# Hybrid layer: adaptive norm, gated convolution, bidirectional recurrence, windowed attention, output projection

A Trainium2 kernel in Tile, and a series of changes to it. Each change is traced through the code, then its result is given.

The kernel splits each fp32 tile of `w_in`, `w_pw` and `w_out` into a high and a low F32R part on ScalarE and VectorE and feeds the products to TensorE, one step of at most two K tiles at a time. Phase one walks thirteen blocks of K tiles; for each of ten column chunks it carries partial sums between PSUM banks of tag "g" (five slots) and SBUF pages in `acc`. Modulation columns are built alongside, either by matmuls that end in `adas` or by vector accumulation in `gboth`, and are then transposed and reduced. Side work runs as Python generators that `run_threads` advances at each tick, so they fix the order in which instructions are issued. Tile derives the waits between engines from that order and gives each tile its slot at its first write.

## The inputs

The reference program's inputs, by name, type and shape:

~~~text
x: float32 [1, 256, 4096]
c: float32 [1, 4096]
ctx: float32 [1, 256, 4096]
c_ctx: float32 [4096]
w_ada: float32 [1, 4096, 12288]
b_ada: float32 [1, 12288]
norm_g: float32 [1, 4096]
w_in: float32 [1, 4096, 13312]
conv_w: float32 [1, 31, 1024]
conv_b: float32 [1, 1024]
ln_g: float32 [1, 1024]
ln_b: float32 [1, 1024]
w_pw: float32 [1, 1024, 1024]
b_pw: float32 [1, 1024]
rconv_w: float32 [1, 2, 4, 1024]
rconv_b: float32 [1, 2, 1024]
w_r: float32 [1, 2, 8, 128, 128]
b_r: float32 [1, 2, 1024]
w_i: float32 [1, 2, 8, 128, 128]
b_i: float32 [1, 2, 1024]
lam: float32 [1, 2, 1024]
rpb: float32 [1, 16, 15, 31]
w_out: float32 [1, 4096, 4096]
final_g: float32 [4096]
~~~

## The kernel

This version passes the check below. Parts that the changes do not touch are left out, as marked.

~~~python
from contextlib import ExitStack
import numpy as np
import concourse.bass as bass
import concourse.tile as tile
from concourse import mybir
from concourse.masks import make_identity
from concourse._compat import with_exitstack
F32 = mybir.dt.float32
F32R = mybir.dt.float32r
AF = mybir.ActivationFunctionType
ALU = mybir.AluOpType
AX = mybir.AxisListType
PSUM = bass.MemoryType.PSUM
P = 128
D = 4096
KT = D // P
T = 256
EPS = 1e-6
SCALE = P ** -0.5
C_VAL, C_GLU, C_AG, C_RX, C_RG, C_Q, C_K, C_V, C_CG = (
    0, 1024, 2048, 3072, 4096, 5120, 7168, 9216, 11264)
BLOCKS = [1, 1, 2, 2, 2, 3, 3, 3, 3, 3, 3, 3, 3]
MODS = [(1, 1, 0), (2, 2, 0), (4, 2, 0), (6, 2, 0), (8, 4, 0), (12, 4, 0), (16, 4, 1), (20, 4, 1), (24, 4, 1),
        (28, 4, 1)]
NPG, NWD, NRAW, NHI = 69, 6, 6, 3
HELD = 12
AHEAD = 4
MM, LO, HI, PAGE = 0.227, 1.25, 1.07, 0.7
CAP = 2.5
@with_exitstack
def tile_hybrid_layer(ctx: ExitStack, tc: tile.TileContext, x, c, cctx_tok, c_ctx, w_ada, b_ada,
                      norm_g, w_in, conv_w, conv_b, ln_g, ln_b, w_pw, b_pw, rconv_w, rconv_b,
                      w_r, b_r, w_i, b_i, lam, rpb, w_out, final_g, masks, out):
    nc = tc.nc
    cp = ctx.enter_context(tc.tile_pool(name="cp", bufs=1))
    wp = ctx.enter_context(tc.tile_pool(name="wp", bufs=2))
    sp = ctx.enter_context(tc.tile_pool(name="sp", bufs=6))
    pg = ctx.enter_context(tc.tile_pool(name="pg", bufs=NPG))
    pp = ctx.enter_context(tc.tile_pool(name="pp", bufs=1, space=PSUM))
    uid = [0]
    def page(shape, dt=F32, name="pg"):
        uid[0] += 1
        return pg.tile(shape, dt, name=f"{name}_{uid[0]}", tag="pg", bufs=NPG)
    def wide(shape, dt=F32, name="wide"):
        uid[0] += 1
        return pg.tile(shape, dt, name=f"{name}_{uid[0]}", tag="wide", bufs=NWD)
    wides = [0]
    def pair(name):
        if wides[0] < NWD:
            wides[0] += 1
            t = wide([P, 2, 512], name=name)
            return [t[:, 0], t[:, 1]], 1
        return [page([P, 512], name=name) for _ in range(2)], 0
    def unpair(p):
        wides[0] -= p[1]
    def bank(name, tag="aux"):
        uid[0] += 1
        return pp.tile([P, 512], F32, name=f"{name}_{uid[0]}", tag=tag, bufs=5 if tag == "g" else 3)
    def small(n, name):
        uid[0] += 1
        return sp.tile([P, n], F32, name=f"{name}_{uid[0]}", tag="small", bufs=8)
    def raw_tile(shape):
        uid[0] += 1
        return wp.tile(shape, F32, name=f"raw_{uid[0]}", tag="raw", bufs=NRAW)
# ... lines 65 to 68 left out
    V, A, S, G = nc.vector, nc.scalar, nc.sync, nc.gpsimd
# ... lines 70 to 73 left out
        def __init__(self, gen, rank):
            self.gen, self.rank, self.at, self.done, self.engine = gen, rank, -1, False, "v"
    def spawn(gen, rank=5):
        th = Thread(gen, rank)
        threads.append(th)
        threads.sort(key=lambda t: t.rank)
        return th
    def advance(th, forced=False):
        while forced or clock[th.engine] > (clock["reserve"] if th.rank > 3 else 0):
            try:
                r = next(th.gen)
            except StopIteration:
                th.done = True
                threads.remove(th)
                return
            if r is None:
                th.at = clock["tick"] + 1
                th.engine = "v" if clock["v"] > clock["a"] else "a"
                return
            clock["v"] -= r[0]
            clock["a"] -= r[1]
            th.engine = "v" if r[0] > r[1] else "a"
    def run_threads():
        for th in list(threads):
            if th.at <= clock["tick"]:
                advance(th, th.rank == 0)
    def drain(*ths):
        for _ in range(2000):
            if all(t.done for t in ths):
                return
            for t in list(threads):
                if not t.done and (t in ths or t.rank == 0 or clock["aux"] > 0):
                    advance(t, True)
            clock["tick"] += 1
        raise RuntimeError("a thread waits for ever")
    def take(n):
        while clock["aux"] + n > clock["limit"]:
            yield None
        clock["aux"] += n
    def give(n):
        clock["aux"] -= n
    with tc.manual_schedule():
        ident = cp.tile([P, P], F32, name="ident")
        make_identity(nc, ident)
        cols = cp.tile([P, 5, P], F32, name="cols")
        where = {}
        q128 = lambda v: v.rearrange("(r q) -> r q", q=P)
        cw_rows = conv_w[0].rearrange("k (t q) -> (k t) q", q=P)
        groups = [
# ... lines 123 to 131 left out
        ]
        def load_rows(gi):
            t = page([P, P], name="rows")
            r = 0
            for name, ap in groups[gi]:
                n = ap.shape[0]
                A.dma_start(t[r:r + n], ap)
                where[name] = (gi, r)
                r += n
            return t, r
        def rows_to_cols(gi, t, r):
            ps = bank("psc")
            tr(ps[:, :r], t[:r], ident[:r, :r])
            V.tensor_copy(cols[:, gi, :r], ps[:, :r])
        def group_thread():
            for gi in (2, 3, 4):
                t, r = load_rows(gi)
                yield None
                yield None
                yield None
                yield from take(1)
                ps = bank("psc")
                tr(ps[:, :r], t[:r], ident[:r, :r])
# ... lines 155 to 160 left out
        def col(name, i, n=1):
            gi, r = where[name]
            return cols[:, gi, r + i:r + i + n]
        r0 = load_rows(0)
        r1 = load_rows(1)
        mask = cp.tile([P, 2, 64], F32, name="mask")
# ... lines 167 to 175 left out
        for cc in range(8):
            for tt in range(4):
                xp[tt, cc] = page([P, 512], name="xp")
                S.dma_start(xp[tt, cc], toks[tt][:, cc * 512:(cc + 1) * 512])
            raw = raw_tile([P, 8, P])
            c0 = D if cc < 4 else 0
            S.dma_start(raw, wada[:, 8 * (cc % 4):8 * (cc % 4) + 8, c0:c0 + P])
            first.append(raw)
        rows_to_cols(0, *r0)
        rows_to_cols(1, *r1)
        warm = cp.tile([P, 1], F32, name="warm")
        A.activation(warm, ident[:, 0:1], AF.Exp)
        scol = cp.tile([P, 64], F32, name="scol")
# ... lines 189 to 198 left out
        ones = cp.tile([P, 1], F32, name="ones")
        G.memset(ones, 1.0)
        tiny = cp.tile([P, 1], F32, name="tiny")
        G.memset(tiny, 1e-30)
        modG = cp.tile([P, KT, 2], F32, name="modG")
        modS = cp.tile([P, KT, 2], F32, name="modS")
        gcol = cp.tile([P, KT], F32, name="gcol")
        gboth = cp.tile([P, 2, 512], F32, name="gboth")
        def mod_columns(part, k0, s, sums):
            dst = (modG if part == 0 else modS)[:, k0:k0 + s, :]
            ba = col("b_ada", (KT if part == 0 else 0) + k0, s)[:, :, None].to_broadcast([P, s, 2])
            V.tensor_add(dst, sums[:, :s], ba)
            if part == 0:
                V.scalar_tensor_tensor(dst, dst, 1.0, col("norm_g", k0, s)[:, :, None].to_broadcast([P, s, 2]),
                                       ALU.add, ALU.mult)
        def mod_matmuls(ps, raw, k, n, W):
            for j in range(n):
                q = (k + j) % 4
                mm(ps[32 * q:32 * q + 32, :W], cpad[(k + j) // 16][:, (k + j) % 16, :], raw[:, j, :],
                   start=(k + j < 4), stop=(k + j >= KT - 4))
        def mod_finish(part, k0, s, ps):
            V.tensor_copy(adas[:, :s * P], ps[:, :s * P])
            give(1)
            yield 0.6 * s / 4 + .1, 0
            yield None
            yield from take(1)
            pm = bank("psm")
            for i in range(s):
                tr(pm[:, i * P:(i + 1) * P], adas[:, i * P:(i + 1) * P], ident)
            yield None
            sums = small(8, "sums").rearrange("p (k o) -> p k o", o=2)
            V.reduce_sum(sums[:, :s], pm[:, :s * P].rearrange("p (k q o) -> p k o q", q=4, o=32)[:, :, 0:2], axis=AX.X)
            mod_columns(part, k0, s, sums)
            give(1)
            yield 0.5, 0
        def mod_finish_vector(k0, s):
            sums = small(8, "sums").rearrange("p (k o) -> p k o", o=2)
            yield None
            yield None
            for b in range(2):
                yield None
                yield from take(1)
                pm = bank("psm")
                for i in range(s):
                    tr(pm[:, i * P:(i + 1) * P], gboth[:, b, i * P:(i + 1) * P], ident)
                yield None
                V.reduce_sum(sums[:, :s, b:b + 1], pm[:, :s * P].rearrange("p (k n) -> p k n", n=P), axis=AX.X)
                give(1)
                yield 0.7, 0
            mod_columns(1, k0, s, sums)
            yield 0.2, 0
        def now(gen):
            for _ in gen:
                pass
        ss = cp.tile([P, 4, 8], F32, name="ss")
        X = {}
        st0 = {}
        for cc in range(8):
# ... lines 257 to 259 left out
            for j in range(4):
                ps = bank("pst", "g")
                for tt in range(4):
                    tr(ps[:, tt * P:(tt + 1) * P], xp[tt, cc][:, j * P:(j + 1) * P], ident)
                pst.append(ps)
            if cc % 4 == 0:
                st0[cc // 4] = bank("psa")
# ... lines 267 to 273 left out
        def rsqrt(y, v, t):
            A.activation(y, v, AF.Sqrt)
            V.reciprocal(y, y)
            V.tensor_mul(t, y, y)
            V.tensor_mul(t, t, v)
            V.tensor_scalar(t, t, -0.5, 1.5, ALU.mult, ALU.add)
            V.tensor_mul(y, y, t)
        rst = cp.tile([P, 4], F32, name="rst")
# ... lines 282 to 288 left out
        R = page([P, 512], name="R")
# ... lines 290 to 310 left out
        def keep_h(ks):
            for k in ks:
                LH[k] = page([P, 2, T], F32R, name="lh")
                A.copy(LH[k], H4[k][:, :, 1].bitcast(F32))
                yield 0, 0.6
        acc = {}
        class Chunk:
            def __init__(self, name, view, ks, c0, kind, ops=None, fresh=True, before=None, after=None, mid=None):
                self.name, self.view, self.ks, self.c0, self.kind, self.ops = name, view, ks, c0, kind, ops
                self.fresh, self.before, self.after, self.mid = fresh, before, after, mid
                self.nb = 4 if kind == "both" else 2
                self.banks = [None] * self.nb
                self.pre = set()
            def steps(self):
                return [Step(self, self.ks[i:i + 2]) for i in range(0, len(self.ks), 2)]
        class Step:
            def __init__(self, ch, kp):
                self.ch, self.kp = ch, kp
                self.us = len(kp) * 3 * (0.48 if ch.kind == "cm" else MM * ch.nb)
                self.loads, self.mods, self.vecs = [], [], []
            def load(self):
                n = len(self.kp)
                self.raw = raw_tile([P, 2, 512])
                S.dma_start(self.raw[:, :n], self.ch.view[:, self.kp[0]:self.kp[0] + n, self.ch.c0:self.ch.c0 + 512])
            def split_high(self):
                n = len(self.kp)
                uid[0] += 1
                self.hi = wp.tile([P, 2, 512], F32R, name=f"hi_{uid[0]}", tag="hi", bufs=NHI)
                A.copy(self.hi[:, :n], self.raw[:, :n])
            def split_low(self):
                n = len(self.kp)
                uid[0] += 1
                self.lo = wp.tile([P, 2, 512], F32R, name=f"lo_{uid[0]}", tag="lo", bufs=NHI)
                V.tensor_sub(self.lo[:, :n], self.raw[:, :n], self.hi[:, :n].bitcast(F32))
                self.raw = None
# ... lines 346 to 372 left out
        hbi = cp.tile([P, 16], F32, name="hbi")
        hbr = cp.tile([P, 16], F32, name="hbr")
        nbr = cp.tile([P, 16], F32, name="nbr")
        p4 = cp.tile([P, 16], F32, name="p4")
        n4 = cp.tile([P, 16], F32, name="n4")
        hlb = cp.tile([P, 8], F32, name="hlb")
        hpw = cp.tile([P, 8], F32, name="hpw")
# ... lines 380 to 409 left out
        def ybs(n):
            return acc[("r", n // 4), n % 4 // 2 * 2][:, (n % 2) * T:(n % 2) * T + T]
        rec_done = [0, 0]
        def recurrence(d):
            if not rec:
                t = [wide([P, 2, 512], name="rec") for _ in range(3)]
                rec.extend([t[0][:, b], t[1][:, b], t[2][:, b]] for b in range(2))
                rec.extend(page([P, 2, 2, P], name="gw") for _ in range(2))
                wides[0] += 3
                clock["reserve"] = 1.5
                rec.append(page([P, 2, T], name="hold"))
            xc, e, ti = rec[d]
            hold = rec[4]
            xc3 = xc.rearrange("p (s t) -> p s t", s=2)
            tap = lambda j: col("rcw", (d * 4 + j) * 8 + n)
            for n in range(8):
                while n > rec_done[1 - d] + 1:
                    yield None
                Xr = acc[("r", n // 4), n % 4]
                x3 = Xr.rearrange("p (s t) -> p s t", s=2)
                gw = rec[2 + n % 2][:, d]
                G.dma_start(gw[:, 0], w_r[0, d, n])
                G.dma_start(gw[:, 1], w_i[0, d, n])
                ci = 8 * d + n
                A.activation(xc, Xr, AF.Identity, scale=tap(3 if d == 0 else 0), bias=col("rcb", ci))
                yield 0, 0.7
                yield None
                for s in (1, 2, 3):
                    if d == 0:
                        o, i_, w = xc3[:, :, s:], x3[:, :, :T - s], tap(3 - s)
                    else:
                        o, i_, w = xc3[:, :, :T - s], x3[:, :, s:], tap(s)
                    V.scalar_tensor_tensor(o, i_, w, o, ALU.mult, ALU.add)
                    yield 0.75, 0
                yield None
                yield from take(2)
                pr, pi = bank("pr"), bank("pi")
                mm(pr, gw[:, 0], xc, start=True, stop=True)
                mm(pi, gw[:, 1], xc, start=True, stop=True)
                yield None
                yield None
                A.activation(ti, pi, AF.Tanh, bias=hbi[:, ci:ci + 1], scale=0.5)
                give(1)
                A.activation(e, pr, AF.Relu, bias=nbr[:, ci:ci + 1], scale=-1.0)
                yield 0, 1.4
                A.activation(pr, pr, AF.Tanh, bias=hbr[:, ci:ci + 1], scale=0.5)
                A.activation(e, e, AF.Exp, scale=-1.0)
# ... lines 457 to 497 left out
        MIX = {}
        def split_mix(ks, src):
            for i, k in enumerate(ks):
                MIX[k] = page([P, 2, T], F32R, name="mix")
                s = src[:, i * T:(i + 1) * T]
                A.copy(MIX[k][:, 0], s)
                V.tensor_sub(MIX[k][:, 1], s, MIX[k][:, 0].bitcast(F32))
        def turned(tm, i):
            ps = bank("turn")
            for j in range(2):
                for b in range(2):
                    tr(ps[:, j * T + b * P:j * T + b * P + P], tm[b][:, (i + j) * P:(i + j + 1) * P], ident)
            return ps
        def silu2(banks):
            ts = pair("sil")
            for t, b in zip(ts[0], banks):
                A.activation(t, b, AF.Tanh, scale=0.5)
                V.scalar_tensor_tensor(t, t, 1.0, b, ALU.add, ALU.mult)
            return ts
# ... lines 517 to 528 left out
            def bias(h):
                for rl in range(2):
                    G.dma_start(B3[64 * rl:64 * rl + 64],
                                bass.AP(tensor=rpb.tensor, offset=rpb.offset + h * 465 + (5 - rl) * 31 - 48,
                                        ap=[[1, 64], [31, 6], [1, 64]]))
                G.tensor_mul(B3, B3, mask[:, 0:1].to_broadcast([P, 6, 64]))
                G.tensor_add(B3, B3, mask[:, 1:2].to_broadcast([P, 6, 64]))
# ... lines 536 to 601 left out
        def conv_in(g, vals, glu):
# ... lines 603 to 622 left out
            unpair(vals)
        def convs(before):
            for n in range(8):
                while len(before) <= n // 4 or not before[n // 4].done:
# ... lines 627 to 636 left out
        SH = {}
        def conv_ln(before):
            while not all(t.done for t in before):
                yield None
# ... lines 641 to 681 left out
            for m in range(4):
# ... lines 683 to 694 left out
                for j in range(2):
                    SH[2 * m + j] = page([P, 2, T], F32R, name="sh")
                    A.copy(SH[2 * m + j][:, 0], o2[:, j])
                    V.tensor_sub(SH[2 * m + j][:, 1], o2[:, j], SH[2 * m + j][:, 0].bitcast(F32))
                yield 0.9, 0.8
            wides[0] -= 2
        def gate_rec(g, sil, before):
            while not all(t.done for t in before):
                yield None
            yield None
            for i in (0, 2):
                yield from take(1)
                ps = turned(sil[0], i)
                yield None
                n = 4 * g + i
                yb = acc[("r", g), i]
                V.scalar_tensor_tensor(yb, yb, 0.5, ps, ALU.mult, ALU.mult)
                give(1)
# ... lines 713 to 717 left out
        PW = []
        def gate_conv(g, sil):
            yield None
            for i in (0, 2):
                yield from take(1)
                ps = turned(sil[0], i)
                yield None
                pw = PW[2 * g + i // 2]
                V.tensor_mul(pw, pw, ps)
                give(1)
                yield 0.75, 0
                yield None
                split_mix([4 * g + i, 4 * g + i + 1], pw)
                yield 0.9, 0.8
            unpair(sil)
        def spill(ch, key):
            for i, b in enumerate(ch.banks):
                if i in ch.pre:
                    A.copy(acc[key, i], b)
                elif (key, i) not in acc:
                    acc[key, i] = page([P, 512], name="acc")
                    (A.copy if i % 2 else V.tensor_copy)(acc[key, i], b)
                else:
                    V.tensor_add(acc[key, i], acc[key, i], b)
        def preload(ch, key):
            for i in range(ch.nb):
                ch.banks[i] = bank("g" + ch.kind, "g")
                if i in ch.pre:
                    A.copy(ch.banks[i], acc[key, i])
        kinds = [("r", 0), ("k", 0), ("v", 0), ("k", 1), ("v", 1), ("k", 2), ("v", 2), ("k", 3), ("r", 1), ("v", 3)]
        starts = [sum(BLOCKS[:i]) for i in range(len(BLOCKS))]
        plan = []
        begin = {}
        t = 0.0
        for bi, s in enumerate(BLOCKS):
            ks = list(range(starts[bi], starts[bi] + s))
            order = sorted(kinds, key=lambda u: u[0] != "r") if bi + 1 == len(BLOCKS) else kinds
            begin[bi] = t
            for ci, key in enumerate(order):
                kind, i = key
                c0 = {"r": C_RX, "k": C_K, "v": C_V}[kind] + 512 * i
                ch = Chunk(key, win, ks, c0, "tm" if kind == "v" else "both", ctx_ops if kind == "v" else None)
                if bi:
                    ch.pre = {1} if kind == "v" else {1, 2, 3}
                    ch.before = lambda ch=ch, key=key: preload(ch, key)
                ch.after = lambda ch=ch, key=key: spill(ch, key)
                ch.block, ch.place = bi, ci
                for st in ch.steps():
                    st.at = t
                    plan.append(st)
                    t += st.us
        end1 = t
        class Mod:
            def __init__(self, part, k0, s, vec):
                self.part, self.k0, self.s, self.vec = part, k0, s, vec
                self.thread = None
                self.held = []
                bi = max(i for i in range(len(BLOCKS)) if starts[i] <= k0)
                self.due = begin[bi] - (0.5 * (begin[bi] - begin[bi - 1]))
                self.n = 2 if s > 2 else 8 // s
            def items(self):
                return [ModItem(self, k) for k in range(0, KT, self.n)]
            def start(self):
                if not self.vec:
                    self.ps = bank("psa")
        class ModItem:
            def __init__(self, mod, k):
                self.mod, self.k, self.due = mod, k, mod.due
            def load(self):
                m = self.mod
                W = m.s * P
                self.raw = raw_tile([P, m.n, W])
                c0 = (D if m.part == 0 else 0) + m.k0 * P
                S.dma_start(self.raw, wada[:, self.k:self.k + m.n, c0:c0 + W])
            def emit(self):
# ... lines 793 to 805 left out
                else:
                    if self.k == 0:
                        m.ps = bank("psa")
                        clock["aux"] += 1
                    m.held.append(self)
                    if m.n * len(m.held) >= 4:
                        for it in m.held:
                            mod_matmuls(m.ps, it.raw, it.k, m.n, m.s * P)
# ... lines 814 to 817 left out
        mods = []
        for k0, s, vec in MODS:
            mods += [Mod(0, k0, s, False), Mod(1, k0, s, bool(vec))]
        def spread(items, steps, attr):
            credit, i = 0.0, 0
            for st in steps:
                need = 0.0
                for j in range(i, len(items)):
                    need = max(need, (j + 1 - i) / max(items[j].due - st.at, st.us))
                credit += need * st.us
                while i < len(items) and credit >= 1.0:
                    credit -= 1.0
                    getattr(st, attr).append(items[i])
                    i += 1
            for it in items[i:]:
                getattr(steps[-1], attr).append(it)
        spread([it for m in mods if not m.vec for it in m.items()], plan, "mods")
        spread([it for m in mods if m.vec for it in m.items()], [st for st in plan if st.ch.block > 3], "vecs")
        ALLK = list(range(KT))
        plan2 = []
        state = {}
        def chunk2(name, c0, after, view=win, ks=ALLK, kind="tm", ops=lat_ops):
            ch = Chunk(name, view, ks, c0, kind, ops)
            ch.after = lambda: after(ch.banks)
            return ch
        def copies(name, scale=None):
            def f(banks):
                ts = pair(name)
                for t, b in zip(ts[0], banks):
                    if scale is None:
                        A.copy(t, b)
                    else:
                        A.mul(t, b, scale)
                return ts
            return f
        def keep(key, f):
            def g(banks):
                state[key] = f(banks)
            return g
        conv_ins, conv_threads, rec_threads, att_threads, mix_threads = [], [], [], [], {}
        def after_glu(g):
            def f(banks):
                ts = pair("glu")
                for t, b in zip(ts[0], banks):
                    A.activation(t, b, AF.Tanh, scale=0.5)
                conv_ins.append(spawn(conv_in(g, state.pop(("val", g)), ts), 1))
                if g == 0:
                    conv_threads.append(spawn(convs(conv_ins), 4))
                    conv_threads.append(spawn(conv_ln(list(conv_threads)), 4))
            return f
        def after_cg(g):
            def f(banks):
                st = {"v": state.pop(("v", g)), "q": state.pop(("q", g)), "cg": silu2(banks)}
                prev = att_threads[-1:]
                def run():
                    while not all(t.done for t in prev):
                        yield None
                    yield None
                    yield from attention(g, st)
                att_threads.append(spawn(run(), 3))
            return f
        def after_rg(g):
            def f(banks):
                mix_threads["rec", g] = spawn(gate_rec(g, silu2(banks), rec_threads), 1)
            return f
        def after_pw(g):
            def f(banks):
                mix_threads["conv", g] = spawn(gate_conv(g, state.pop(("ag", g))), 1)
                for i, b in enumerate(banks):
                    t = page([P, 512], name="pw")
                    for j in range(2):
                        n = 4 * g + 2 * i + j
                        V.tensor_scalar(t[:, j * T:j * T + T], b[:, j * T:j * T + T], 0.25, hpw[:, n:n + 1],
                                        ALU.mult, ALU.add)
                    PW.append(t)
            return f
        conv_chunks = lambda g: [chunk2("val", C_VAL + 512 * g, keep(("val", g), copies("val", 0.5))),
                                 chunk2("glu", C_GLU + 512 * g, after_glu(g))]
        att_chunks = lambda g: [chunk2("vl", C_V + 512 * g, keep(("v", g), copies("vl"))),
                                chunk2("q", C_Q + 512 * g, keep(("q", g), copies("qt", SCALE))),
                                chunk2("cg", C_CG + 512 * g, after_cg(g))]
        chunks2 = [chunk2("rg", C_RG + 512 * g, after_rg(g)) for g in range(2)]
        chunks2 += att_chunks(0) + conv_chunks(0) + att_chunks(1) + conv_chunks(1) + att_chunks(2) + att_chunks(3)
        chunks2 += [chunk2("ag", C_AG + 512 * g, keep(("ag", g), silu2)) for g in range(2)]
        chunks2 += [chunk2("pw", 512 * g, after_pw(g), wpw, list(range(8)), "cm", lambda k: SH[k]) for g in range(2)]
        chunks2[-2].need = lambda: drain(*conv_threads)
        korder = list(range(16, 32)) + list(range(8, 16)) + list(range(8))
        s2 = cp.tile([P, 2, 8], F32, name="s2")
        Y, XR, FG, GL = {}, {}, {}, {}
        mix_ops = lambda k, b: (MIX[k][:, 0, b * P:(b + 1) * P], MIX[k][:, 1, b * P:(b + 1) * P])
        gates = {}
        def rows_in(oc):
            c0 = oc * 512
            XR[oc] = []
            for tt in range(2):
                t = page([P, 512], name="xr")
                G.dma_start(t, x[0, tt * P:(tt + 1) * P, c0:c0 + 512])
                XR[oc].append(t)
            FG[oc] = page([P, 512], name="fg")
            G.dma_start(FG[oc], final_g[c0:c0 + 512][None, :].to_broadcast([P, 512]))
            GL[oc] = page([P, 512], name="gl")
            while oc // 2 not in gates or not gates[oc // 2].done:
                yield None
            yield from take(1)
            pgl = bank("pgl")
            for j in range(4):
                tr(pgl[:, j * P:(j + 1) * P], gcol[:, 4 * oc + j:4 * oc + j + 1].to_broadcast([P, P]), ident)
            yield None
            A.copy(GL[oc], pgl)
            give(1)
            yield 0, 0.6
        def row(tt, oc, b):
            y = Y[tt, oc] = page([P, 512], name="y")
            xr = XR[oc][tt]
            V.tensor_mul(y, b, GL[oc])
            V.tensor_add(y, y, xr)
            A.activation(xr, y, AF.Square, accum_out=s2[:, tt, oc:oc + 1])
        def gains(oc):
            yield None
            for tt in range(2):
                V.tensor_mul(Y[tt, oc], Y[tt, oc], FG[oc])
                yield 0.7, 0
        row_threads = {}
        def after_out(oc):
            def f(banks):
                for tt in range(2):
                    row(tt, oc, banks[tt])
                spawn(gains(oc), 3)
            return f
        chunks3 = []
        for oc in range(8):
            ch = chunk2("out", 512 * oc, after_out(oc), wout, korder if oc < 7 else korder[:-HELD], "tm", mix_ops)
            ch.oc = oc
            if oc == 7:
                ch.after = None
            chunks3.append(ch)
        t = 0.0
        for ch in chunks2 + chunks3:
            for st in ch.steps():
                st.at = t
                plan2.append(st)
                t += st.us
        class GItem:
            def __init__(self, sg, k, due):
                self.sg, self.k, self.due = sg, k, due
            def load(self):
                self.raw = raw_tile([P, 1024])
                S.dma_start(self.raw, wada[:, self.k, 2 * D + 1024 * self.sg:2 * D + 1024 * self.sg + 1024])
            def emit(self):
                a, s = gboth.rearrange("p a b -> p (a b)"), scol[:, self.k:self.k + 1]
                if self.k == 0:
                    V.tensor_scalar(a, self.raw, s, None, ALU.mult)
                else:
                    V.scalar_tensor_tensor(a, self.raw, s, a, ALU.mult, ALU.add)
                clock["v"] -= 1.22
                if self.k == KT - 1:
                    gates[self.sg] = spawn(self.finish(), 0)
                self.raw = None
            def finish(self):
                yield None
                yield None
                yield from take(1)
                pm = bank("psg")
                a = gboth.rearrange("p a b -> p (a b)")
                for j in range(8):
                    mm(pm[:, j:j + 1], a[:, j * P:(j + 1) * P], ones, start=True, stop=True)
                yield None
                V.tensor_add(gcol[:, 8 * self.sg:8 * self.sg + 8], pm[:, 0:8], col("b_ada", 2 * KT + 8 * self.sg, 8))
                give(1)
                yield 0.1, 0
        at3 = [st.at for st in plan2 if st.ch in chunks3 and st.kp[0] == korder[0]]
        gi = []
        for sg in range(4):
            due = at3[0] * (sg + 1) / 2 - 30 if sg < 2 else at3[2 * sg] + 10
            gi += [GItem(sg, k, due) for k in range(KT)]
        spread(gi, [st for st in plan2 if st.ch not in chunks2[:5]], "vecs")
        steps = plan + plan2
        for i, st in enumerate(steps):
            st.index = i
        loads = []
        for i, st in enumerate(steps):
            loads.append((i - 2, st))
            loads += [(i, it) for it in st.mods + st.vecs]
        loads.sort(key=lambda u: u[0])
        loaded = [0]
        def load_until(i):
            while loaded[0] < len(loads) and loads[loaded[0]][0] <= i:
                loads[loaded[0]][1].load()
                loaded[0] += 1
        def split(i):
            if i < len(steps):
                steps[i].split_high()
        h_threads = {}
        load_until(AHEAD - 1)
        steps[0].split_high()
        now(make_h([0]))
        steps[0].split_low()
        steps[1].split_high()
        steps[1].split_low()
        spawn(group_thread(), 6)
        H_DONE = {0}
        def mods_done(ks):
            return all(m.thread is not None and m.thread.done for m in mods if set(range(m.k0, m.k0 + m.s)) & set(ks))
        def next_h(bi):
            ks = list(range(starts[bi], starts[bi] + BLOCKS[bi]))
            while not mods_done(ks):
                yield None
            yield from make_h(ks)
        def do_step(i):
            st = steps[i]
            ch = st.ch
            head, tail = st.kp[0] == ch.ks[0], st.kp[-1] == ch.ks[-1]
            if head and getattr(ch, "need", None):
                ch.need()
            if ch in chunks3 and ch.oc == 0:
                for k in st.kp:
                    if k >= 16:
                        drain(*att_threads[:(k - 16) // 4 + 1])
                    else:
                        drain(mix_threads["rec" if k >= 8 else "conv", k % 8 // 4])
            if head and ch.block is not None and ch.place == 0:
                if ch.block:
                    drain(h_threads[ch.block])
                if ch.block + 1 < len(BLOCKS):
                    h_threads[ch.block + 1] = spawn(next_h(ch.block + 1), 0)
            if head and ch.block is not None and ch.place == 5:
                spawn(keep_h(ch.ks), 1)
            load_until(i + AHEAD)
            ahead = steps[i + 2] if i + 2 < len(steps) else None
            share = len(ahead.kp) / 2 if ahead else 0.0
            clock["v"] = min(max(clock["v"], -CAP), CAP) - LO * share
            clock["a"] = min(max(clock["a"], -CAP), CAP) - HI * share
            if tail:
                clock["v"] -= PAGE * (ch.nb - len(ch.pre))
                clock["a"] -= PAGE * (1.7 * len(ch.pre) if ch.block else 1)
            if ahead:
                ahead.split_high()
            work = st.mods + st.vecs
            n = len(st.kp)
            for p in range(ch.nb * n):
                b, j = divmod(p, n)
                st.products(b, j)
                us = st.us / (ch.nb * n)
                clock["v"] += us
                clock["a"] += us
                while len(work) * ch.nb * n > (len(st.mods) + len(st.vecs)) * (ch.nb * n - 1 - p):
                    work.pop(0).emit()
                run_threads()
                clock["tick"] += 1
                if p == n - 1 and ahead:
                    ahead.split_low()
            if tail:
                if ch.after is not None:
                    ch.after()
                nxt = steps[i + 1].ch if i + 1 < len(steps) else None
                if nxt is not None and nxt.before is not None:
                    nxt.before()
                if ch.block == len(BLOCKS) - 1 and ch.place == 1:
                    rec_threads.extend(spawn(recurrence(d), 2) for d in range(2))
            if ch in chunks3 and i + 1 < len(steps) and head:
                if ch.oc == 0:
                    row_threads[0] = spawn(rows_in(0), 2)
                if ch.oc + 1 < 8:
                    row_threads[ch.oc + 1] = spawn(rows_in(ch.oc + 1), 2)
        for ch in chunks2 + chunks3:
            ch.block = None
        for i in range(len(steps)):
            ch = steps[i].ch
            if ch in chunks3 and steps[i].kp[-1] == ch.ks[-1] and ch.oc < 7:
                drain(row_threads[ch.oc])
            do_step(i)
        bk = chunks3[-1].banks
        drain(row_threads[7], *threads)
        held = []
        c0 = 7 * 512
        raws = []
        for i in range(KT - HELD, KT, 2):
            kp = korder[i:i + 2]
            raw = raw_tile([P, 2, 512])
            S.dma_start(raw, wout[:, kp[0]:kp[0] + 2, c0:c0 + 512])
            raws.append((kp, raw))
        for kp, raw in raws:
            for j, k in enumerate(kp):
                hi, lo = page([P, 512], F32R, name="hh"), page([P, 512], F32R, name="hl")
                A.copy(hi, raw[:, j])
                V.tensor_sub(lo, raw[:, j], hi.bitcast(F32))
                held.append((k, hi, lo))
        for tt in range(2):
            for k, hi, lo in held:
# ... lines 1107 to 1129 left out
_INS = ["x", "c", "ctx", "c_ctx", "w_ada", "b_ada", "norm_g", "w_in", "conv_w", "conv_b", "ln_g", "ln_b",
        "w_pw", "b_pw", "rconv_w", "rconv_b", "w_r", "b_r", "w_i", "b_i", "lam", "rpb", "w_out", "final_g"]
def _window():
    qc = 63 - np.arange(P) % 64
    start = np.clip(qc - 8, 0, 48)
    kc = np.arange(64)
    inside = (kc[None, :] >= start[:, None]) & (kc[None, :] < start[:, None] + 16)
    return np.stack([inside, np.where(inside, 0.0, -1e30)], axis=1).astype(np.float32)
def kernel(**inputs):
# ... lines 1139 to 1142 left out
    def add(name, a):
        a = np.ascontiguousarray(a)
        arrays[name] = a
        args.append(nc.dram_tensor(name, a.shape, mybir.dt.from_np(a.dtype), kind="ExternalInput").ap())
# ... lines 1147 to 1150 left out
    args.append(nc.dram_tensor("out_0_dram", (1, T, D), F32, kind="ExternalOutput").ap())
# ... lines 1152 to 1156 left out
~~~

## The check

Each version is built for the chip and then run in the instruction-level simulator with its race detector on. The run must end, and the outputs must be finite and agree with the reference within bounds. A version can fail by a data race (a PSUM bank conflict among them), a semaphore race, a deadlock, NaN or inf, wrong values, a read of memory that it has not written, or a refusal by the build. The simulator fills memory that was never written with NaN and refuses most reads of bytes that still belong to an earlier tile. Tile gives a tile its slot at its first write; tiles of one tag take their slots in the order in which the code first writes them, while other ready work may be reordered; a deadlock over slots is found when the kernel is built.

## Change 1, to the kernel above

~~~diff
--- before.py
+++ after.py
@@ -20,7 +20,7 @@
 C_VAL, C_GLU, C_AG, C_RX, C_RG, C_Q, C_K, C_V, C_CG = (
     0, 1024, 2048, 3072, 4096, 5120, 7168, 9216, 11264)
 BLOCKS = [1, 1, 2, 2, 2, 3, 3, 3, 3, 3, 3, 3, 3]
-MODS = [(1, 1, 0), (2, 2, 0), (4, 2, 0), (6, 2, 0), (8, 4, 0), (12, 4, 0), (16, 4, 1), (20, 4, 1), (24, 4, 1),
+MODS = [(1, 1, 0), (2, 2, 0), (4, 2, 0), (6, 2, 0), (8, 4, 0), (12, 4, 1), (16, 4, 0), (20, 4, 1), (24, 4, 1),
         (28, 4, 1)]
 NPG, NWD, NRAW, NHI = 69, 6, 6, 3
 HELD = 12
@@ -106,6 +106,9 @@
                     advance(t, True)
             clock["tick"] += 1
         raise RuntimeError("a thread waits for ever")
+    def pause(n):
+        for _ in range(n):
+            yield None
     def take(n):
         while clock["aux"] + n > clock["limit"]:
             yield None
@@ -220,7 +223,7 @@
             V.tensor_copy(adas[:, :s * P], ps[:, :s * P])
             give(1)
             yield 0.6 * s / 4 + .1, 0
-            yield None
+            yield from pause(6)
             yield from take(1)
             pm = bank("psm")
             for i in range(s):
@@ -233,15 +236,16 @@
             yield 0.5, 0
         def mod_finish_vector(k0, s):
             sums = small(8, "sums").rearrange("p (k o) -> p k o", o=2)
-            yield None
-            yield None
+            yield from pause(6)
+            pms = []
             for b in range(2):
-                yield None
                 yield from take(1)
                 pm = bank("psm")
                 for i in range(s):
                     tr(pm[:, i * P:(i + 1) * P], gboth[:, b, i * P:(i + 1) * P], ident)
-                yield None
+                pms.append(pm)
+            yield None
+            for b, pm in enumerate(pms):
                 V.reduce_sum(sums[:, :s, b:b + 1], pm[:, :s * P].rearrange("p (k n) -> p k n", n=P), axis=AX.X)
                 give(1)
                 yield 0.7, 0
@@ -730,20 +734,19 @@
                 split_mix([4 * g + i, 4 * g + i + 1], pw)
                 yield 0.9, 0.8
             unpair(sil)
-        def spill(ch, key):
-            for i, b in enumerate(ch.banks):
-                if i in ch.pre:
-                    A.copy(acc[key, i], b)
-                elif (key, i) not in acc:
-                    acc[key, i] = page([P, 512], name="acc")
-                    (A.copy if i % 2 else V.tensor_copy)(acc[key, i], b)
-                else:
-                    V.tensor_add(acc[key, i], acc[key, i], b)
-        def preload(ch, key):
-            for i in range(ch.nb):
+        def spill(ch, i):
+            key, b = ch.name, ch.banks[i]
+            if i in ch.pre:
+                A.copy(acc[key, i], b)
+            elif (key, i) not in acc:
+                acc[key, i] = page([P, 512], name="acc")
+                (A.copy if i % 2 else V.tensor_copy)(acc[key, i], b)
+            else:
+                V.tensor_add(acc[key, i], acc[key, i], b)
+        def preload(ch, i):
+            if i < ch.nb and i in ch.pre and ch.banks[i] is None:
                 ch.banks[i] = bank("g" + ch.kind, "g")
-                if i in ch.pre:
-                    A.copy(ch.banks[i], acc[key, i])
+                A.copy(ch.banks[i], acc[ch.name, i])
         kinds = [("r", 0), ("k", 0), ("v", 0), ("k", 1), ("v", 1), ("k", 2), ("v", 2), ("k", 3), ("r", 1), ("v", 3)]
         starts = [sum(BLOCKS[:i]) for i in range(len(BLOCKS))]
         plan = []
@@ -758,9 +761,7 @@
                 c0 = {"r": C_RX, "k": C_K, "v": C_V}[kind] + 512 * i
                 ch = Chunk(key, win, ks, c0, "tm" if kind == "v" else "both", ctx_ops if kind == "v" else None)
                 if bi:
-                    ch.pre = {1} if kind == "v" else {1, 2, 3}
-                    ch.before = lambda ch=ch, key=key: preload(ch, key)
-                ch.after = lambda ch=ch, key=key: spill(ch, key)
+                    ch.pre = {0} if kind == "v" else {0, 1, 2}
                 ch.block, ch.place = bi, ci
                 for st in ch.steps():
                     st.at = t
@@ -773,7 +774,7 @@
                 self.thread = None
                 self.held = []
                 bi = max(i for i in range(len(BLOCKS)) if starts[i] <= k0)
-                self.due = begin[bi] - (0.5 * (begin[bi] - begin[bi - 1]))
+                self.due = begin[bi] - min(25.0, 0.5 * (begin[bi] - begin[bi - 1]))
                 self.n = 2 if s > 2 else 8 // s
             def items(self):
                 return [ModItem(self, k) for k in range(0, KT, self.n)]
@@ -1050,6 +1051,11 @@
             if tail:
                 clock["v"] -= PAGE * (ch.nb - len(ch.pre))
                 clock["a"] -= PAGE * (1.7 * len(ch.pre) if ch.block else 1)
+            nxt = steps[i + 1].ch if tail and i + 1 < len(steps) else None
+            spilled = tail and ch.block is not None
+            if spilled:
+                for b in range(1 if ch.nb == 4 else 2):
+                    preload(nxt, b)
             if ahead:
                 ahead.split_high()
             work = st.mods + st.vecs
@@ -1066,12 +1072,12 @@
                 clock["tick"] += 1
                 if p == n - 1 and ahead:
                     ahead.split_low()
+                if spilled and j == n - 1:
+                    spill(ch, b)
+                    preload(nxt, b + (1 if ch.nb == 4 else 2))
             if tail:
                 if ch.after is not None:
                     ch.after()
-                nxt = steps[i + 1].ch if i + 1 < len(steps) else None
-                if nxt is not None and nxt.before is not None:
-                    nxt.before()
                 if ch.block == len(BLOCKS) - 1 and ch.place == 1:
                     rec_threads.extend(spawn(recurrence(d), 2) for d in range(2))
             if ch in chunks3 and i + 1 < len(steps) and head:
~~~

The change spills and preloads phase-one banks one at a time, moves `ch.pre` to the first banks, swaps two `MODS` flags, caps `due`, and lengthens pauses in the finish threads. Two things are to be checked: whether every bank `preload` fills has a free "g" slot and set written-bits before its products, and whether `adas` and `gboth` stay unwritten until the transposes after `pause(6)` read them.

In a tail step a four-bank chunk holds at most four "g" banks and `preload(nxt, 0)` takes one more, at most the fifth. Each later `preload` follows the `spill` of bank `b`, which releases one. A two-bank chunk plus `nxt` banks 0, 1 and 2 also makes five. The unseeded bank stays `None` until its products, as block 0's banks already did. `acc[ch.name, i]` was spilled one block earlier.

ScalarE copies leave the written-bits alone, the Trainium skill's page "PSUM — Partial Sum Buffer" states. Block 0's unseeded banks passed through all five slots, and their products, like those of later tenants, write the whole bank that `spill` reads. The bits are set, so seeded products accumulate.

The closest `adas` writes are those of the group at 1: the copies fall at ticks 6 and 14, while `pause(6)` places the transposes at tick 12. For `gboth`, the closest pair is the last item of the group at 12 and the first of the group at 20, 8 ticks apart. Both halves are transposed at the sixth.

Verdict: it passes the check.

Result: the version passed the check.

## Change 2, on top of change 1

~~~diff
--- before.py
+++ after.py
@@ -20,7 +20,7 @@
 C_VAL, C_GLU, C_AG, C_RX, C_RG, C_Q, C_K, C_V, C_CG = (
     0, 1024, 2048, 3072, 4096, 5120, 7168, 9216, 11264)
 BLOCKS = [1, 1, 2, 2, 2, 3, 3, 3, 3, 3, 3, 3, 3]
-MODS = [(1, 1, 0), (2, 2, 0), (4, 2, 0), (6, 2, 0), (8, 4, 0), (12, 4, 1), (16, 4, 0), (20, 4, 1), (24, 4, 1),
+MODS = [(1, 1, 0), (2, 2, 0), (4, 2, 0), (6, 2, 0), (8, 4, 0), (12, 4, 0), (16, 4, 1), (20, 4, 1), (24, 4, 1),
         (28, 4, 1)]
 NPG, NWD, NRAW, NHI = 69, 6, 6, 3
 HELD = 12
@@ -445,7 +445,7 @@
                         o, i_, w = xc3[:, :, :T - s], x3[:, :, s:], tap(s)
                     V.scalar_tensor_tensor(o, i_, w, o, ALU.mult, ALU.add)
                     yield 0.75, 0
-                yield None
+                yield from pause(2)
                 yield from take(2)
                 pr, pi = bank("pr"), bank("pi")
                 mm(pr, gw[:, 0], xc, start=True, stop=True)
~~~

The change returns the vector flag in `MODS` from the group at 12 to the group at 16, and makes `recurrence` pause two ticks instead of one before `take(2)`. Two things are to be checked: whether `mod_finish_vector` transposes all of `gboth` before the next vector group's first write, and whether the later `recurrence` steps leave the "pg", "wide" and "aux" slots free of a circular wait.

The vector groups are now 16, 20, 24 and 28, with 16 items each. From block 4 on, 64 items due by `begin[11]` minus 25 set the rate in `spread`. At the first step of block 9 the credit is 0.92 + 0.88 = 1.79, and item 48, the last of the group at 24, lands there. The next step adds 0.43 to the remaining 0.79, so item 49, the first of the group at 28, lands there.

The first of these steps also carries one matmul item. With two pieces over 8 products, the vector item is emitted at `p` = 4, since 8 > 2·3. The next step has 4 products and one piece, emitted at `p` = 0. The two are 4 ticks apart, but `pause(6)` holds the transposes back six. `gboth` is overwritten first. Tile orders accesses as issued, so no race appears, yet `modS` for K tiles 24 to 27 is built from the opening partial sums of the group at 28.

`recurrence` starts only in block 12, so its extra tick neither causes nor mends this; the output values are wrong.

Verdict: it gives wrong values.

Result: the version gave wrong values.

~~~text
output 0 (1, 256, 4096): relative error 6.244e-02 (under 2e-2 is asked for); farthest at (0, 150, 2415): 11.06081485748291 for 4.85745096206665
~~~

## Change 3, on top of change 1

~~~diff
--- before.py
+++ after.py
@@ -243,9 +243,7 @@
                 pm = bank("psm")
                 for i in range(s):
                     tr(pm[:, i * P:(i + 1) * P], gboth[:, b, i * P:(i + 1) * P], ident)
-                pms.append(pm)
-            yield None
-            for b, pm in enumerate(pms):
+                yield None
                 V.reduce_sum(sums[:, :s, b:b + 1], pm[:, :s * P].rearrange("p (k n) -> p k n", n=P), axis=AX.X)
                 give(1)
                 yield 0.7, 0
~~~

The change makes `mod_finish_vector` transpose, reduce and give back one `psm` bank for each half of `gboth` in turn, instead of transposing both halves before the first reduction. Two things are to be checked: whether each `take(1)` is matched by one `give(1)` around its bank's use, and whether the second half of `gboth` is transposed before the next vector group's first item overwrites it.

Each pass of the loop now runs `take(1)`, `bank("psm")`, the transposes, `V.reduce_sum` and `give(1)`: two takes and two gives over the two halves. The reduction is the bank's last reader and is issued before the `give`. The thread claims one "aux" unit at a time where the version it starts from claimed two.

Let the last item of a vector group fall on tick 0. `pause(6)` puts the first half's transposes on tick 6. One `yield None` later, on tick 7, the reduction returns the unit and the second half is transposed.

The closest boundary is from the group at 12 to the group at 20. Its last two items share the first step of block 5's ("k", 2) chunk with two matmul items, so four pieces over 8 products go out at `p` = 0, 2, 4 and 6. The 4-tick tail step has no vector item. In the first ("v", 2) step a matmul item precedes the vector item, which goes out at `p` = 2. That is 2 + 4 + 2 = 8 ticks; the other boundaries have 12 and 18. The second half is read one tick before the overwrite.

Verdict: it passes the check.

Result: the version passed the check.
